# Row-mean kernel: last result store issued from the ScalarE queue, with the custom kernel-end sequence adapted to it

A Trainium2 kernel in Tile, reviewed for correctness before it was run.

## The reference

~~~python
import numpy as np
def setup_inputs():
    batch, seq, dim = 32, 512, 1024
    return {
        "x": np.random.randn(batch, seq, dim).astype(np.float32),
        "divisor": float(dim),
    }
def reference(x: np.ndarray, divisor: float) -> np.ndarray:
    return (np.sum(x, axis=-1) / divisor).astype(np.float32)
import numpy as _np_drawn
_drawn = setup_inputs
def setup_inputs():
    _np_drawn.random.seed(247205658)
    return _drawn()
~~~

## The kernel before

This version passed the check below.

~~~python
import copy
import dataclasses
from contextlib import ExitStack
import concourse.bass as bass
import concourse.tile as tile
from concourse import bass_utils, mybir
from concourse._compat import with_exitstack
F32 = mybir.dt.float32
ADD = mybir.AluOpType.add
COPY = mybir.ActivationFunctionType.Copy
AX = mybir.AxisListType.X
SP = mybir.EngineType.SP
DVE = mybir.EngineType.DVE
POOL = mybir.EngineType.Pool
def start_loads_at_once(nc):
    first, body = nc.main_func.blocks[0], nc.main_func.blocks[1]
    loads = []
    for i in body.instructions:
        if i.engine == SP:
            if type(i).__name__ != "InstDMACopy" or (i.sync_info and i.sync_info.on_wait):
                break
            loads.append(i)
    names = {i.name for i in loads}
    assert names
    body.instructions = [i for i in body.instructions if i.name not in names]
    at = next(
        k for k, i in enumerate(first.instructions) if i.engine == SP and type(i).__name__ == "InstDrain"
    )
    first.instructions = first.instructions[:at] + loads + first.instructions[at:]
def with_sync(i, on_wait=None, on_update=None):
    s = i.sync_info or mybir.SyncInfo(on_wait=(), on_update=())
    return copy.replace(
        i,
        sync_info=mybir.SyncInfo(
            on_wait=s.on_wait if on_wait is None else on_wait,
            on_update=s.on_update if on_update is None else on_update,
        ),
    )
def latest_wait_first(nc):
    def rank(i, w):
        own = {"DVE": "DVE_", "Activation": "Activation_", "SP": "DVE_", "Pool": "DVE_"}
        if w.ant_name.startswith("DMAHW") and i.engine != SP:
            return 0
        return 1 if w.ant_name.startswith(own.get(str(i.engine).split(".")[-1], "?")) else 2
    for block in nc.main_func.blocks[1:2]:
        block.instructions = [
            with_sync(i, on_wait=tuple(sorted(i.sync_info.on_wait, key=lambda w: rank(i, w))))
            if i.sync_info and len(i.sync_info.on_wait) > 1
            else i
            for i in block.instructions
        ]
def close_while_storing(nc, landed):
    body, end = nc.main_func.blocks[1], nc.main_func.blocks[-1]
    own = dict(sync_type="semaphore", id=landed.num, ant_name=landed.name)
    def update(mode, value):
        return (mybir.SyncUpdate(update_mode=mode, update_value=value, **own),)
    store = [i for i in body.instructions if i.engine == SP and type(i).__name__ == "InstDMACopy"][-1]
    (lane,) = store.sync_info.on_update
    (done,) = [w for w in store.sync_info.on_wait if w.ant_name.startswith("DVE_")]
    result = [i for i in body.instructions if i.engine == DVE and i.sync_info and i.sync_info.on_update][-1]
    (count,) = result.sync_info.on_update
    assert (count.id, count.update_mode, count.update_value) == (done.id, "sem-inc", 1)
    drain, *rest = end.instructions
    assert drain.engine == SP and type(drain).__name__ == "InstDrain"
    needs = {w.id: w for w in drain.sync_info.on_wait}
    assert needs[lane.id].wait_value > lane.update_value
    needs[lane.id] = dataclasses.replace(
        needs[lane.id], wait_value=needs[lane.id].wait_value - lane.update_value
    )
    assert needs[done.id].wait_value == done.wait_value
    needs[done.id] = dataclasses.replace(done, wait_value=done.wait_value - 1)
    last = nc.sync.wait_ge(landed, 17).ins
    assert nc.main_func.blocks[-1].instructions[-1].name == last.name
    (clear,) = [i for i in rest if getattr(i, "op_name", "") == "EVENT_SEMAPHORE_RANGE_CLEAR"]
    body.instructions = [
        with_sync(i, on_update=update("sem-inc", 1)) if i.name == result.name else i
        for i in body.instructions
        if i.name != store.name
    ]
    issued = dataclasses.replace(done, id=landed.num, ant_name=landed.name, wait_value=1)
    stores = {
        u.id
        for i in body.instructions
        if i.engine == SP and type(i).__name__ == "InstDMACopy" and "out_" in str(i.outs[0])
        for u in i.sync_info.on_update
    }
    before = [w for w in needs.values() if w.id not in stores]
    after = [w for w in needs.values() if w.id in stores]
    waits = [nc.sync.wait_ge(landed, 1).ins for _ in range(len(before) + len(after))]
    waits = [with_sync(i, on_wait=(w,), on_update=()) for i, w in zip(waits, before + after)]
    end.instructions = [
        *waits[: len(before)],
        with_sync(store, on_wait=(issued,), on_update=update("sem-add-imm", 16)),
        *waits[len(before) :],
        copy.replace(clear, engine=SP),
        with_sync(last, on_update=update("sem-sub-imm", 17)),
    ]
@with_exitstack
def kernel_body(
    ctx: ExitStack,
    tc: tile.TileContext,
    x: bass.AP,
    divisor: float,
    out: bass.AP,
):
    nc = tc.nc
    landed = nc.alloc_semaphore("landed")
    nc.at_finalize(start_loads_at_once)
    nc.at_finalize(latest_wait_first)
    nc.at_finalize(lambda nc: close_while_storing(nc, landed))
    xf = x.flatten_outer_dims()
    N, D = xf.shape
    P = nc.NUM_PARTITIONS
    scale = 1.0 / float(divisor)
    J = N // P
    assert J * P == N
    F, L = 15, 16
    M = J - F - L
    W = M + L
    x_first = bass.AP(tensor=x.tensor, offset=0, ap=[[F * D, P], [D, F], [1, D]])
    x_main = bass.AP(tensor=x.tensor, offset=P * F * D, ap=[[W * D, P], [D, M], [1, D]])
    x_last = bass.AP(tensor=x.tensor, offset=P * F * D + M * D, ap=[[W * D, P], [D, L], [1, D]])
    o_first = bass.AP(tensor=out.tensor, offset=0, ap=[[F, P], [1, F]])
    o_main = bass.AP(tensor=out.tensor, offset=P * F, ap=[[W, P], [1, M]])
    o_last = bass.AP(tensor=out.tensor, offset=P * F + M, ap=[[W, P], [1, L]])
    first = [(2, 0), (13, 0)]
    main = [(14, 0)] * 5 + [(14, 4), (13, 5)]
    last = [(9, 4), (4, 2), (2, 1)]
    assert sum(n for n, _ in first) == F
    assert sum(n for n, _ in main) == M and sum(n for n, _ in last) == L - 1
    pad = ctx.enter_context(tc.tile_pool(name="pad", bufs=1))
    pad.tile([P, 224], F32, name="pad")
    bulk = ctx.enter_context(tc.tile_pool(name="bulk", bufs=3))
    one = ctx.enter_context(tc.tile_pool(name="one", bufs=1))
    psum = ctx.enter_context(tc.tile_pool(name="junk", bufs=4, space=bass.MemoryType.PSUM))
    c = 512
    t4 = one.tile([P, 4, D], F32, name="t4")
    t2 = one.tile([P, 2, D], F32, name="t2")
    pa = one.tile([P, 768], F32, name="pa")[:, :c]
    pb = one.tile([P, D - c + 16], F32, name="pb")[:, : D - c + 2]
    res0 = one.tile([P, F], F32, name="res0")
    res = one.tile([P, M], F32, name="res")
    fin = one.tile([P, L], F32, name="fin")
    nc.gpsimd.memset(pb[:, D - c :], 0.0)
    def load(dst, src):
        tc.keep_in_program_order(nc.sync.dma_start(out=dst, in_=src))
    def act_sum(dst, src, by=1.0):
        junk = psum.tile([P, D], F32, name="junk")
        nc.scalar.activation(junk, src, COPY, scale=by, accum_out=dst)
    def dve_mean(dst, src, by=scale):
        h = src.shape[-1] // 2
        nc.vector.tensor_tensor_reduce(
            out=src[:, :h], in0=src[:, :h], in1=src[:, h:], scale=by, scalar=0.0,
            op0=ADD, op1=ADD, accum_out=dst,
        )
    for loads, src, dst in ((first, x_first, res0), (main, x_main, res)):
        j = 0
        for rows, on_act in loads:
            t = bulk.tile([P, 14, D], F32, name="t")
            load(t[:, :rows, :], src[:, j : j + rows, :])
            d = rows - on_act
            for i in range(d, rows):
                act_sum(dst[:, j + i : j + i + 1], t[:, i, :])
            nc.vector.reduce_sum(out=dst[:, j : j + d], in_=t[:, :d, :], axis=AX)
            j += rows
        nc.gpsimd.tensor_scalar_mul(out=dst, in0=dst, scalar1=scale)
    j = 0
    for rows, on_act in last:
        t = bulk.tile([P, 14, D], F32, name="t")[:, :rows, :] if rows > 4 else t4 if rows == 4 else t2
        load(t, x_last[:, j : j + rows, :])
        d = rows - on_act
        for i in range(rows):
            if i < d:
                dve_mean(fin[:, j + i : j + i + 1], t[:, i, :])
            else:
                act_sum(fin[:, j + i : j + i + 1], t[:, i, :], by=scale)
        j += rows
    load(pa, x_last[:, j, :c])
    load(pb[:, : D - c], x_last[:, j, c:])
    tc.keep_in_program_order(nc.sync.dma_start(out=o_first, in_=res0))
    tc.keep_in_program_order(nc.sync.dma_start(out=o_main, in_=res))
    dve_mean(pb[:, D - c : D - c + 1], pa, by=1.0)
    dve_mean(fin[:, j:], pb)
    tc.keep_in_program_order(nc.sync.dma_start(out=o_last, in_=fin))
_INS = ['x', 'divisor']
_OUTS = [((32, 512), 'float32')]
_NUMBERS = {'divisor': 1024.0}
def kernel(**inputs):
    import numpy as _np
    import concourse.bacc as _bacc
    import concourse.tile as _tile
    from concourse import mybir as _mybir
    from concourse.bass_utils import run_bass_kernel_spmd as _run
    nc = _bacc.Bacc("TRN2", target_bir_lowering=False, num_devices=1)
    arrays, args = {}, []
    for name in _INS:
        if name in _NUMBERS:
            args.append(_NUMBERS[name])
            continue
        a = _np.ascontiguousarray(inputs[name])
        if a.dtype.kind in "iu":
            a = a.astype(_np.int64)
        arrays[f"in_{name}_dram"] = a
        args.append(nc.dram_tensor(f"in_{name}_dram", a.shape, _mybir.dt.from_np(a.dtype), kind="ExternalInput").ap())
    for i, (shape, dtype) in enumerate(_OUTS):
        dt = _mybir.dt.from_np(_np.dtype(dtype))
        args.append(nc.dram_tensor(f"out_{i}_dram", shape, dt, kind="ExternalOutput").ap())
    with _tile.TileContext(nc) as tc:
        kernel_body(tc, *args)
    r = _run(nc, [arrays], core_ids=[0])
    got = tuple(r.results[0][f"out_{i}_dram"] for i in range(len(_OUTS)))
    return got[0]
~~~

## The change

The kernel streams 64 MiB of rows through SBUF, sums each row of 1024 on VectorE or ScalarE, scales by 1/1024 and stores the means. A finalize hook replaces the usual closing barrier with a short sequence in which semaphores are drained and cleared while the last store is still in flight. This version issues that last store from the ScalarE DMA queue instead of SP, so that it starts as soon as the final VectorE reduction signals `landed`. SP meanwhile carries on with the closing waits and the clear.

~~~diff
--- before.py
+++ after.py
@@ -11,8 +11,9 @@
 AX = mybir.AxisListType.X
 SP = mybir.EngineType.SP
 DVE = mybir.EngineType.DVE
 POOL = mybir.EngineType.Pool
+ACT = mybir.EngineType.Activation
 def start_loads_at_once(nc):
     first, body = nc.main_func.blocks[0], nc.main_func.blocks[1]
     loads = []
     for i in body.instructions:
@@ -53,9 +54,9 @@
     body, end = nc.main_func.blocks[1], nc.main_func.blocks[-1]
     own = dict(sync_type="semaphore", id=landed.num, ant_name=landed.name)
     def update(mode, value):
         return (mybir.SyncUpdate(update_mode=mode, update_value=value, **own),)
-    store = [i for i in body.instructions if i.engine == SP and type(i).__name__ == "InstDMACopy"][-1]
+    (store,) = [i for i in body.instructions if i.engine == ACT and type(i).__name__ == "InstDMACopy"]
     (lane,) = store.sync_info.on_update
     (done,) = [w for w in store.sync_info.on_wait if w.ant_name.startswith("DVE_")]
     result = [i for i in body.instructions if i.engine == DVE and i.sync_info and i.sync_info.on_update][-1]
     (count,) = result.sync_info.on_update
@@ -180,9 +181,9 @@
     tc.keep_in_program_order(nc.sync.dma_start(out=o_first, in_=res0))
     tc.keep_in_program_order(nc.sync.dma_start(out=o_main, in_=res))
     dve_mean(pb[:, D - c : D - c + 1], pa, by=1.0)
     dve_mean(fin[:, j:], pb)
-    tc.keep_in_program_order(nc.sync.dma_start(out=o_last, in_=fin))
+    tc.keep_in_program_order(nc.scalar.dma_start(out=o_last, in_=fin))
 _INS = ['x', 'divisor']
 _OUTS = [((32, 512), 'float32')]
 _NUMBERS = {'divisor': 1024.0}
 def kernel(**inputs):
~~~

## The check

The check is the build for the chip, then a run in the instruction-level simulator with its race detector on. The run must end, and the outputs must be finite and agree with the reference within bounds. The ways it can end:

A. it passes
B. a data race: two accesses to the same memory (SBUF, PSUM or DRAM) that nothing orders, a PSUM bank conflict among them
C. a semaphore race: a wait that different increments can meet, or an increment or clear that is not ordered with a wait and can change what the wait sees
D. deadlock or hang: instructions wait on each other for ever, whether the build finds the cycle, the simulator stops, or the run times out
E. NaN or inf turns up in an output or on the way
F. wrong values: finite, but they differ from the reference by more than the check allows
G. a read of memory that was never written or still holds another tile's data, or an access out of bounds
H. the build refuses the kernel: no space, an operand or instruction that the hardware rules do not allow, or a check of the builder such as low-precision accumulation
I. the chip stops the program with an error

## The review, before the run

**Unchanged parts.**
- Rows: F=15, L=16, M=97. The groups sum to 15, 97 and 15, and the last row is split into `pa` and `pb`. The output regions are disjoint.
- The final reduction covers 514 columns: 512 loaded, the partial sum from `pa`, and one memset zero. Everything read is written, and fp32 is ample.
- PSUM `junk` is four tiles of two banks, exactly eight banks.

**Hook selection and asserts.** `(store,) = [... i.engine == ACT ...]` finds one DMA, since all others are on `nc.sync`. It still needs the last VectorE tick, so `(done,)` unpacks. `needs[lane.id].wait_value > lane.update_value` holds if the eight HWDGE lanes rotate over all issuers: the 17th DMA then reuses a lane. A lane private to ScalarE would fail the assert, which is a small build risk.

**Count on `landed`.** The last VectorE instruction adds 1 and the store adds 16. The store waits for 1; SP's last instruction waits for 17 and subtracts 17. The subtraction follows the store's wait because it needs the store's 16. Safe.

**The clear against the last VectorE instruction.** The end block is one list, but its members run on two engines. Formerly SP executed `waits[:before]`, then the store with its `landed >= 1` wait, then `waits[after]`, then `copy.replace(clear, engine=SP)`. The store's wait therefore held SP until the last VectorE instruction had finished.

Now that wait sits on ScalarE, and SP goes from the `before` waits to the `after` waits to the clear. What SP knows about VectorE is `done.wait_value - 1`, the tick of the instruction before the last. The last one, `dve_mean(fin[:, j:], pb)`, no longer increments the VectorE semaphore; it increments `landed` only.

That instruction itself waits on Tile semaphores: the lane of the `pb` load, and the VectorE tick for the column written by `dve_mean(pb[:, D - c : D - c + 1], pa, by=1.0)`. SP waits for the same two conditions, so both engines are released by the same events. Nothing orders VectorE's wait before SP's range clear.

The `after` waits cover only `o_first` and `o_main`, which do not depend on the last reduction. SP first looks at `landed` in its final instruction, after the clear. This is a clear unordered with a wait; with unlucky timing VectorE would see zero and hang.

**`fin` against the store.** ScalarE writes columns 5–8, 11–12 and 14 with `act_sum(..., by=scale)`. `with_sync(store, on_wait=(issued,), ...)` discards every wait Tile gave the store, including any on ScalarE's completion. On SP this was covered by the `before` waits, which include ScalarE's last tick.

On the ScalarE queue only program order remains. The Trainium skill's PSUM page says a sequencer waits only for earlier engine instructions to be dispatched, not completed. Reuse of `junk` gives ScalarE waits on itself only about four activations back, so the newest `fin` columns are not covered. The VectorE reductions do not wait for those activations either. This is a second hole, a data race on `fin`, if the detector separates issue from completion within one engine. The VectorE columns are safe through `landed`.

**Which comes first.** `pb` landing releases both engines. VectorE then needs roughly 0.4 µs for 257 element pairs before ScalarE may issue the store. SP needs only the two earlier stores, queued directly behind `pb`, and can reach the clear in similar time. The values themselves would probably be right, so a detector report is likelier than wrong numbers.

**Least trust:** the clear in `end.instructions`, which lost its `landed >= 1` predecessor on SP. Keeping an SP wait on `landed >= 1` before the clear, and a ScalarE completion wait ahead of the store, would close both holes.

Chances: A 11%, B 32%, C 43%, D 4%, E 0.5%, F 1%, G 0.5%, H 7%, I 1%.

Forecast: C.

## The result

The version failed with a semaphore race.

~~~text
SemaphoreRace: SP (I-211) clears semaphore 104:DVE_49 from 18 to 0 and is not ordered after DVE (I-250)'s wait for it >= 18, which this update can make false again: on hardware the wait may pass before that, after it, or never.
~~~

## The repair

A later version passed the same check. Against the failing version:

~~~diff
--- before.py
+++ after.py
@@ -70,7 +70,7 @@
     )
     assert needs[done.id].wait_value == done.wait_value
     needs[done.id] = dataclasses.replace(done, wait_value=done.wait_value - 1)
-    last = nc.sync.wait_ge(landed, 17).ins
+    last = nc.sync.wait_ge(landed, 18).ins
     assert nc.main_func.blocks[-1].instructions[-1].name == last.name
     (clear,) = [i for i in rest if getattr(i, "op_name", "") == "EVENT_SEMAPHORE_RANGE_CLEAR"]
     body.instructions = [
@@ -78,7 +78,7 @@
         for i in body.instructions
         if i.name != store.name
     ]
-    issued = dataclasses.replace(done, id=landed.num, ant_name=landed.name, wait_value=1)
+    issued = dataclasses.replace(done, id=landed.num, ant_name=landed.name, wait_value=2)
     stores = {
         u.id
         for i in body.instructions
@@ -87,14 +87,19 @@
     }
     before = [w for w in needs.values() if w.id not in stores]
     after = [w for w in needs.values() if w.id in stores]
+    others = tuple(w for w in store.sync_info.on_wait if w.id != done.id)
+    own_done = with_sync(nc.scalar.wait_ge(landed, 1).ins, on_wait=others, on_update=update("sem-inc", 1))
+    issued_too = nc.sync.wait_ge(landed, 2).ins
     waits = [nc.sync.wait_ge(landed, 1).ins for _ in range(len(before) + len(after))]
     waits = [with_sync(i, on_wait=(w,), on_update=()) for i, w in zip(waits, before + after)]
     end.instructions = [
         *waits[: len(before)],
+        own_done,
         with_sync(store, on_wait=(issued,), on_update=update("sem-add-imm", 16)),
+        issued_too,
         *waits[len(before) :],
         copy.replace(clear, engine=SP),
-        with_sync(last, on_update=update("sem-sub-imm", 17)),
+        with_sync(last, on_update=update("sem-sub-imm", 18)),
     ]
 @with_exitstack
 def kernel_body(
~~~

## Which parts matter

Each of these was run through the same check:

- only the part of the repair at lines 73 to 73 (from `last = nc.sync.wait_ge(landed, 17).ins`) of the failing version: failed with a semaphore race, as before
- only the part of the repair at lines 81 to 81 (from `issued = dataclasses.replace(done, id=landed.num, ant_name=landed.name`) of the failing version: failed with a semaphore race, as before
- only the part of the repair at lines 90 to 90 (from `waits = [nc.sync.wait_ge(landed, 1).ins for _ in range(len(before) + l`) of the failing version: failed with a semaphore race, as before
- the repair without its part at lines 73 to 73 (from `last = nc.sync.wait_ge(landed, 17).ins`) of the failing version: failed with a semaphore race ("SemaphoreRace: SP (I-223) waits for semaphore $100 landed >= 17, which can be met part-way through Activation (I-155) (incremented it to 18): on hardware the wait may pass before all of it has landed.")
- the repair without its part at lines 81 to 81 (from `issued = dataclasses.replace(done, id=landed.num, ant_name=landed.name`) of the failing version: failed with a data race ("RaceCondition: Single-core race (core 0) / READ(fin_74) without proper synchronization with prior op WRITE(fin_74) which is DVE instruction #10, but this READ is only synchronized with DVE instructions through #7. The current op is SDMA packets on HWDGE queue of Activation (qActDynamicHW) engines 0,1,2,3,4,5,6,7,8,9,10,11,12,13,14,15 (#0 on engine 0). / Prior Instruction I-125 : DVE TENSOR_TENSOR_REDUCE_ADD_ADD wait:S[DMAHW1_49]>=32 out=[dt.float32@t_123_set:[[14336, 128], [1, 512]], dt.float32@fin_74_set:[[16, 128], [1, 1]]] in=[dt.float32@t_123_set:[[1")
- the repair without its part at lines 94 to 97 (from `with_sync(store, on_wait=(issued,), on_update=update("sem-add-imm", 16`) of the failing version: failed with a semaphore race, as before

## Why

The fault is a lost ordering. Moving the last store to `nc.scalar.dma_start` and selecting it with `i.engine == ACT` also moved its wait, `issued` (`landed >= 1`), from SP to ScalarE. Before the change, SP executed that wait between the `before` waits and the clear. It was the only thing on SP, ahead of the clear, that required the last VectorE instruction to have finished.

The numbers in the message can be counted from the code. VectorE issues 9 `reduce_sum` instructions, two for `first` and seven for `main`. The groups in `last` add 5 + 2 + 1 = 8 `dve_mean` instructions, and two more follow for `pa` and `pb`: 19 in all. The hook replaces the 19th's update with an increment of `landed`, so `DVE_49` ends at 18. The 19th, `dve_mean(fin[:, j:], pb)`, reads the column written by the 18th, which fits I-250's wait for `>= 18`. SP's own wait is `done.wait_value - 1`, also 18.

The 18th increment therefore meets both engines' waits on `DVE_49`. Once its other `before` waits are met, SP needs only the `after` waits, for the two earlier stores, before `copy.replace(clear, engine=SP)` takes 18 to 0. SP's next look at `landed` is the final `>= 17`, after the clear. Nothing places VectorE's wait before the clear, and that is the message.

By the code, the line that removes the reported race is `issued_too`, SP's wait for `landed >= 2`, placed ahead of the clear. Reaching 2 needs both the last VectorE instruction and `own_done`, so VectorE's wait on `DVE_49` has passed by then. This is a real ordering, not a silenced check. Without the part at lines 94 to 97, which puts `own_done` and `issued_too` into the block and raises the subtraction, the race returns as before. The parts at 73, 81 and 90 each fail as before when applied alone. The part at 90 only builds the waits, and the later assignment to `end.instructions` drops them.

`own_done` does other work. It restores the waits in `others`, which `on_wait=(issued,)` had thrown away, and executes them on ScalarE ahead of the store. Its increment also tells SP that those waits are over before the clear.

Because `own_done` shares `landed`, the counts must follow: 1 + 1 + 16 = 18. With the final wait left at 17, it can be met part-way through the store's 16, which run to 18. With `issued` left at 1, `own_done` alone satisfies it, and the store reads `fin` ordered only through VectorE instruction #7. These two lines do not cure the original race; they keep the new count sound.

No run separates `issued_too` from `own_done`. One SP wait for `landed >= 1` before the clear, with the old counts, should remove the reported race (not run). Whether the failing version also races on ScalarE's `fin` columns is not settled: the contents of `others` are not printed, and the only `fin` race shown is on a VectorE write in a run that lacked line 81.

## On a chip

Yes, it could do harm: if SP's clear lands before VectorE's wait has passed, that wait for 18 is never met, `landed` gets nothing, and neither the store nor SP's last wait can proceed. The tool message says the wait may pass before, after or never on hardware, and the rest follows from the code. How often the timing would allow it is not shown, and SP's two extra waits for the earlier stores may give VectorE time to pass first but do not order it.

## The review in hindsight

The forecast was right, and so was the cause. The deciding step was "Now that wait sits on ScalarE, and SP goes from the `before` waits to the `after` waits to the clear", followed by the observation that SP and the last VectorE instruction wait for the same tick. That pair of unordered actions is what the tool reported.

The proposed cure has a possible flaw. "Keeping an SP wait on `landed >= 1` before the clear, and a ScalarE completion wait ahead of the store" would leave the new ScalarE wait itself unordered with the clear if it used a semaphore in the cleared range. That is the same kind of race on another engine (not run). The repair avoids it by letting `own_done` increment `landed` and making SP wait for 2.

The `fin` hole on the ScalarE columns remains unproven. The repair does restore the discarded waits, but no run isolates that.

## What to carry to other kernels

When an instruction moves to another engine's queue, list what its wait was ordering for the instructions behind it on the old queue, not only what it guarded for itself. A semaphore clear needs, on its own engine, proof that every wait on that semaphore has passed; seeing the same value that the waiter waits for is not such proof. If a second increment joins a shared semaphore, recompute every threshold and the final subtraction: here a store threshold left at 1 gave a data race, and a final wait left at 17 could be met part-way through the DMA's 16.
